# A change to a kernel

A Trainium2 kernel in Tile. Each change is traced through the code before it is run; then its result is given, and at the end why.

## The inputs

From the reference program:

~~~python
D_MODEL = 1024
BATCH = 1
SEQ = 1024
DEPTH = 1
PLE_DIM = 256
D_FF = 2816
EPS = 1e-6
GLA_HEADS = 4
GLA_DK = 128
GLA_DV = 256
GLA_LOWRANK = 16
GLA_TAU = 16.0
GLA_CHUNK = 64
DSA_HEADS = 8
DSA_LATENT = 128
IDX_HEADS = 8
IDX_DIM = 64
TOPK_MAX = 256
Q_BLOCK = 128
REL_BUCKETS = 32
REL_MAX_DIST = 128
IN_SIZES = (
    GLA_HEADS * GLA_DK,
    GLA_HEADS * GLA_DK,
    GLA_HEADS * GLA_DV,
    GLA_HEADS * GLA_DV,
    GLA_LOWRANK,
    DSA_HEADS * DSA_LATENT,
    DSA_LATENT,
    IDX_HEADS * IDX_DIM,
    IDX_DIM,
    IDX_HEADS,
    2 * D_MODEL,
)
D_IN = sum(IN_SIZES)
kernel_name = "gla_dsa_parallel_hybrid_macaron"
_drawn_inputs = setup_inputs
def setup_inputs(seed: int = 0) -> dict:
    key = jax.random.key(seed)
    ks = jax.random.split(key, 24)
    L, D, F = DEPTH, D_MODEL, D_FF
    def dense(k, shape, fan_in):
        return jax.random.normal(k, shape, jnp.float32) * (fan_in ** -0.5)
    def gain(k, shape):
        return 1.0 + 0.05 * jax.random.normal(k, shape, jnp.float32)
    return {
        "x": jax.random.normal(ks[0], (BATCH, SEQ, D), jnp.float32),
        "p": jax.random.normal(ks[1], (DEPTH, BATCH, SEQ, PLE_DIM), jnp.float32),
        "ffn1_norm": gain(ks[2], (L, D)),
        "ffn1_w_in": dense(ks[3], (L, D, 2 * F), D),
        "ffn1_w_out": dense(ks[4], (L, F, D), F),
        "mix_norm": gain(ks[5], (L, D)),
        "mix_w_in": dense(ks[6], (L, D, D_IN), D),
        "gla_alpha_w": dense(ks[7], (L, GLA_LOWRANK, GLA_HEADS * GLA_DK), GLA_LOWRANK),
        "gla_alpha_b": 0.1 * jax.random.normal(ks[8], (L, GLA_HEADS * GLA_DK), jnp.float32),
        "gla_out_norm": gain(ks[9], (L, GLA_HEADS * GLA_DV)),
        "gla_w_out": dense(ks[10], (L, GLA_HEADS * GLA_DV, D), GLA_HEADS * GLA_DV),
        "ckv_norm": gain(ks[11], (L, DSA_LATENT)),
        "dsa_w_out": dense(ks[12], (L, DSA_HEADS * DSA_LATENT, D), DSA_HEADS * DSA_LATENT),
        "rel_bias": 0.5 * jax.random.normal(ks[13], (REL_BUCKETS, DSA_HEADS), jnp.float32),
        "mix_w_out": dense(ks[14], (L, D, D), D),
        "ffn2_norm": gain(ks[15], (L, D)),
        "ffn2_w_in": dense(ks[16], (L, D, 2 * F), D),
        "ffn2_w_out": dense(ks[17], (L, F, D), F),
        "ple_norm": gain(ks[18], (L, D)),
        "ple_w_gate": dense(ks[19], (L, D, D), D),
        "ple_w_proj": dense(ks[20], (L, PLE_DIM, D), PLE_DIM),
        "final_norm": gain(ks[21], (D,)),
    }
def setup_inputs(seed=0):
    import zlib
    import numpy as np
    out = dict(_drawn_inputs(seed))
    spreads = {}
    factors = {'gla_alpha_b': 4.714,
     'gla_out_norm': 11.206,
     'ckv_norm': 8.0,
     'ffn2_norm': 3.299,
     'ple_norm': 55.328}
    for name, (base, spread) in spreads.items():
        noise = np.random.default_rng([zlib.crc32(name.encode()), seed]).standard_normal(out[name].shape)
        drawn = base * np.exp(spread * noise) if base else spread * noise
        out[name] = __import__('jax').numpy.asarray(drawn.astype(out[name].dtype))
    for name, factor in factors.items():
        out[name] = (out[name] * factor).astype(out[name].dtype)
    return out
~~~

## The kernel

This version passes the check below. Parts that the changes do not touch are left out, as marked.

~~~python
import math
from contextlib import ExitStack
import numpy as np
import concourse.bass as bass
import concourse.tile as tile
from concourse import mybir
F32 = mybir.dt.float32
FR = mybir.dt.float32r
U8 = mybir.dt.uint8
I32 = mybir.dt.int32
AF = mybir.ActivationFunctionType
ALU = mybir.AluOpType
AX = mybir.AxisListType
NOSYNC = mybir.DependencyInfo(mybir.DependencyClass.NoSync, mybir.DependencyReason.DATA)
PSUM = bass.MemoryType.PSUM
DRAM = bass.MemoryType.DRAM
P = 128
T = 1024
KD = 8
NF = 22
KP = KD // 2
FP = NF // 2
ROLE = (0, 2, 1, 3)
SETS = [(ROLE[r], list(range(r))) for r in (1, 2, 3)]
SETS += [(ROLE[k % 4], list(range(k, k + 4))) for k in range(FP - 4)]
SETS += [(ROLE[k % 4], list(range(k, FP))) for k in (FP - 3, FP - 1, FP - 2, FP - 4)]
EARLY = 3
TURN = [(i + 3) % FP for i in range(FP)]
PLAIN = 3
ORDER = (0, 1, 2, 3, 4, 5, 7, 6)
EPS = 1e-6
TOPK_PACE = 7.3
LAT_SHARE = 0.99
H = 4
LEVELS = (1, 2, 4, 8, 16, 32, 64)
AH = 8
SCALE = 128.0 ** -0.5
LOW31 = 2 ** 31 - 1
TINY = 2.0 ** -126
SIGNED = 6
TOPK_ROUND = 5.0
FUTURE = -2.0e38
NEG = -1.0e30
SEVEN = (1, 6, 7, 5, 4, 2, 3)
BLOCK = {1: 0, 2: 1, 4: 2, 5: 3, 6: 4, 7: 5, 3: 6}
G1, GM, G2, GP, GF, GO = (8 * i for i in range(6))
GAB, GCK, NG = 48, 52, 53
MISC, IQ, DKV, GQ, GK, GV, DQ, GR, GT = 0, 1, 5, 6, 10, 14, 22, 30, 38
def F(ap):
    return ap.bitcast(F32)
class Layer:
    def __init__(self, tc, a):
        self.tc, self.nc, self.a = tc, tc.nc, a
        self.pe = None
        self.te, self.ve, self.ac, self.pl = (_InOrder(tc, getattr(tc.nc, e)) for e in ("tensor", "vector", "scalar", "gpsimd"))
    def pool(self, name, bufs=1, side=None, space=None):
        kw = {}
        if space is not None:
            kw["space"] = space
        if space is not DRAM:
            kw["reuse_waits"] = "tile"
        if side is not None:
            kw["side"] = side
        cm = self.tc.tile_pool(name=name, bufs=bufs, **kw)
        return cm
    def unit(self, pool, tag, name, dtype=F32, bufs=None, shape=(P, T)):
        kw = {} if bufs is None else {"bufs": bufs}
        return pool.tile(list(shape), dtype, tag=tag, name=name, **kw)
    def banks(self, **tags):
        if self.pe is not None:
            self.pe.close()
        self.pe = ExitStack()
        self.pp = self.pe.enter_context(self.pool("ps" + "".join(tags), space=PSUM))
        self.tags = tags
        self.turn = {"d": 0, "s": 0}
    def psum(self, shape, dtype, tag=None, name=None):
        if tag in self.tags:
            return self.pp.tile(shape, dtype, tag=tag, name=name, bufs=self.tags[tag])
        more = {"d": "e", "s": "t"}[tag]
        own = {"d": 2, "s": 1}[tag]
        n = own + self.tags.get(more, 0)
        i = self.turn[tag]
        self.turn[tag] = (i + 1) % n
        if i < own:
            return self.pg.tile(shape, dtype, tag=tag, name=name, bufs=own)
        return self.pp.tile(shape, dtype, tag=more, name=name, bufs=self.tags[more])
    def weight(self, src, kt, small=None, ac=None, eng=None):
        nc = self.nc
        def tile_(tag, dtype):
            if small is not None:
                return small.tile([P, kt * P], dtype, tag="m", name=tag)
            return self.wp.tile([P, kt * P], dtype, tag=tag, name=tag, bufs=2)
        raw = tile_("wr", F32)
        nc.sync.dma_start(raw, src)
        wh = tile_("wh", FR)
        wl = tile_("wl", FR)
        (ac or nc.scalar).activation(wh, raw, AF.Copy)
        (eng or self.weng).tensor_tensor(wl, raw, F(wh), op=ALU.subtract)
        return wh, wl
    def dense(self, src, kt, xs, w=None, halves=(0, 1), te=None, mid=None, order=None):
        te = te or self.nc.tensor
        wh, wl = w or self.weight(src, kt)
        ps = {h: self.psum([P, 512], F32, tag="d", name="pd") for h in halves}
        for i, k in enumerate(order or range(kt)):
            self.products(te, ps, (wh, wl), k, xs[k], i == 0, i == kt - 1)
            if mid is not None and i == kt - 3:
                next(mid, None)
        return [(slice(h * 512, h * 512 + 512), ps[h]) for h in halves]
    def products(self, te, ps, w, k, x, first, last):
        (wh, wl), (xh, xl) = w, x
        ks = slice(k * P, (k + 1) * P)
        for ww, moving in ((wh, (xh, xl)), (wl, (xh,))):
            for h in ps:
                for v in moving:
                    te.matmul(ps[h], ww[:, ks], v[:, h * 512:h * 512 + 512],
                              start=first and ww is wh and v is xh, stop=last and ww is wl)
    def split(self, src, pool, tag, gain=None, ac=None, eng=None):
        ac, eng = ac or self.nc.scalar, eng or self.nc.vector
        xh = pool.tile([P, T], FR, tag=tag, name="xh")
        xl = pool.tile([P, T], FR, tag=tag, name="xl")
        if gain is None:
            ac.activation(xh, src, AF.Copy)
            eng.tensor_tensor(xl, src, F(xh), op=ALU.subtract)
        else:
            g = self.gains[:, gain:gain + 1]
            ac.activation(xh, src, AF.Copy, scale=g)
            eng.scalar_tensor_tensor(xl, src, g, F(xh), op0=ALU.mult, op1=ALU.subtract)
        return xh, xl
    def rfactor(self, ss, n, out, direct=True, c0=0, c1=8):
        for _ in self.rsteps(ss, n, out, self.nc.tensor, direct, c0, c1):
            pass
    def rsteps(self, ss, n, out, te, direct=True, c0=0, c1=8):
        nc = self.nc
        nb = c1 - c0
        r = self.rp.tile([P, 8], F32, tag="r8", name="r8", bufs=2)[:, :nb]
        for a in range(c0, c1, 4):
            pt = self.psum([P, 4, P], F32, tag="s", name="pstat")
            for c in range(4):
                te.transpose(pt[:, c, :], ss[:, (a + c) * P:(a + c + 1) * P], self.ident)
            nc.vector.tensor_reduce(r[:, a - c0:a - c0 + 4], pt, axis=AX.X, op=ALU.add)
        nc.vector.tensor_scalar(r, r, 1.0 / n, EPS, op0=ALU.mult, op1=ALU.add)
        nc.gpsimd.tensor_tensor(r, r, self.mhalf[:, :nb], op=ALU.pow)
        if direct:
            dg = ss[:, c0 * P:c1 * P]
            nc.vector.tensor_tensor(dg.rearrange("p (c t) -> p c t", c=nb),
                                    self.ident[:, None, :].broadcast_to([P, nb, P]),
                                    r[:, :, None].broadcast_to([P, nb, P]), op=ALU.mult)
            yield
            for a in range(0, nb * P, 512):
                ps = self.psum([P, 512], F32, tag="s", name="pr")
                te.matmul(ps, self.ones, dg[:, a:a + 512], start=True, stop=True)
                nc.scalar.activation(out[:, c0 * P + a:c0 * P + a + 512], ps, AF.Copy)
            return
        pt = self.psum([P, 512], F32, tag="s", name="pr")
        te.transpose(pt[:nb, :P], r, self.ident)
        rt = self.rp.tile([P, P], F32, tag="rt", name="rt", bufs=1)
        nc.vector.tensor_copy(rt[:nb, :], pt[:nb, :P])
        row = self.dr.tile([nb, P], F32, name="d_r")
        nc.sync.dma_start(row, rt[:nb, :])
        w = row[:, :]
        nc.sync.dma_start(out[:, c0 * P:c1 * P], bass.AP(w.tensor, w.offset, [[0, P], [1, nb * P]]))
    def sums7(self, src, plain):
        nc = self.nc
        raw = self.wp.tile([P, 8, P], F32, tag="wr", name="wr", bufs=2)
        nc.sync.dma_start(raw[:, :4, :].rearrange("p a b -> p (a b)"), src)
        if not plain:
            a21, a11, a12, a22, s1, s2, s3, s4 = (raw[:, i, :] for i in range(8))
            add, sub = ALU.add, ALU.subtract
            for o, x, y, op in ((s1, a21, a22, add), (s2, s1, a11, sub), (s3, a11, a21, sub), (s4, a12, s2, sub)):
                self.pl.tensor_tensor(o, x, y, op=op)
        return raw, slice(0, 4) if plain else slice(1, 8)
    def split7(self, raw, use):
        nc = self.nc
        n = use.stop - use.start
        wh = self.wp.tile([P, n, P], FR, tag="wh", name="wh", bufs=2)
        wl = self.wp.tile([P, n, P], FR, tag="wl", name="wl", bufs=2)
        self.ac.activation(wh, raw[:, use, :], AF.Copy)
        self.ve.tensor_tensor(wl, raw[:, use, :], F(wh), op=ALU.subtract)
        return wh, wl
    def seven(self, w, xs, ps, first, last):
        wh, wl = w
        for p in SEVEN:
            i, x = BLOCK[p], xs[p]
            for ww, half in ((wh, 0), (wh, 1), (wl, 0)):
                self.te.matmul(ps[p], ww[:, i, :], x[:, half * 512:half * 512 + 512],
                                      start=first and ww is wh and half == 0, stop=last and ww is wl)
    def start(self, w):
        raws = [self.sums7(w[0, kp], True) for kp in range(2)]
        ready = [self.split7(*r) for r in raws]
        self.first = [self.sums7(w[0, 2], True)], ready
        self.at = 3
    def part(self, src, pool, tag, eng):
        o = pool.tile([P, T], FR, tag=tag, name="xo")
        self.ac.activation(o[:, :512], src, AF.Copy)
        eng.tensor_tensor(o[:, 512:], src, F(o[:, :512]), op=ALU.subtract)
        return o
    def ffn(self, hs, xs, R, w_in, w_out, gain, gain2, d, pool, xa, follow, beside=None):
        nc = self.nc
        hid = d["hid"]
        R, rs = R
        lo, hi = slice(0, 512), slice(512, 1024)
        steps = [(w_in[f, kp], f < PLAIN) for f in range(NF) for kp in range(KP)]
        steps += [(w_out[n, TURN[i]], False) for n, pairs in SETS for i in pairs]
        raws, ready = self.first
        self.first, follow = [], list(follow)
        xin, ops, made = {}, {}, []
        def ahead():
            ready.append(self.split7(*raws.pop(0)))
            if steps[self.at:]:
                raws.append(self.sums7(*steps[self.at]))
                self.at += 1
        def m():
            return pool.tile([P, 512], F32, tag="m", name="m")
        def sums(b1, b2, eng):
            t1, t2, t3, t4 = m(), m(), m(), m()
            for e, o, x, y in ((self.ve, t1, b1[:, hi], b1[:, lo]), (self.pl, t3, b2[:, hi], b1[:, hi]),
                               (eng, t2, b2[:, hi], t1), (self.pl, t4, b2[:, lo], t2)):
                e.tensor_tensor(o, x, y, op=ALU.subtract)
            return t1, t2, t3, t4
        def load(src, *tiles):
            b = []
            for j in tiles:
                t = pool.tile([P, T], F32, tag="t", name="b")
                nc.sync.dma_start(t, src[j])
                b.append(t)
            return b
        def early(kp):
            b = []
            for j in (2 * kp, 2 * kp + 1):
                t = pool.tile([P, T], F32, tag="t", name="xs")
                self.ve.scalar_tensor_tensor(t, hs[j], self.gains[:, gain + j:gain + j + 1], R,
                                               op0=ALU.mult, op1=ALU.mult)
                nc.sync.dma_start(d["xn"][j], t)
                b.append(t)
            t1, t2, t3, t4 = sums(*b, self.pl)
            nc.sync.dma_start(d["t4"][kp], t4)
            yield
            xin[kp] = {p: self.part(t, pool, "xb", self.ve) for p, t in ((6, t2), (7, t3), (5, t1))}
        def late(kp):
            b1, b2 = load(d["xn"], 2 * kp, 2 * kp + 1)
            t4 = m()
            nc.sync.dma_start(t4, d["t4"][kp])
            for p, t in ((1, b1[:, lo]), (4, t4), (2, b2[:, lo]), (3, b2[:, hi])):
                xin[kp][p] = self.part(t, xa, "x", self.pl if p > 3 else self.ve)
        def parts(i, *todo):
            for p, t in todo:
                ops.setdefault(i, {})[p] = self.part(t, *((xa, "x") if p < 5 else (pool, "xb")), self.ve)
        def pairs():
            b1, t23 = load(hid, 2 * TURN[0]) + load(d["ts"], 0)
            for i in range(EARLY):
                j = 2 * TURN[i]
                t14, = load(d["ts"], 2 * i + 1)
                parts(i, (1, b1[:, lo]), (6, t23[:, lo]), (7, t23[:, hi]))
                yield i
                b2, = load(hid, j + 1)
                parts(i, (5, t14[:, lo]), (4, t14[:, hi]))
                yield i
                if i + 1 < EARLY:
                    b1, t23 = load(hid, 2 * TURN[i + 1]) + load(d["ts"], 2 * i + 2)
                else:
                    nx = load(hid, 2 * TURN[i + 1], 2 * TURN[i + 1] + 1)
                parts(i, (2, b2[:, lo]), (3, b2[:, hi]))
                yield i + 1
            for i in range(EARLY, FP):
                b1, b2 = nx
                t1, t2, t3, t4 = sums(b1, b2, self.ve)
                parts(i, (1, b1[:, lo]), (2, b2[:, lo]), (3, b2[:, hi]))
                yield i
                if i + 1 < FP:
                    nx = load(hid, 2 * TURN[i + 1], 2 * TURN[i + 1] + 1)
                parts(i, (6, t2), (7, t3), (5, t1), (4, t4))
                yield i + 1
        def banks(keys):
            return {p: self.psum([P, 512], F32, tag="d", name="pd") for p in keys}
        def combine(ps):
            m1, u2, u3 = m(), m(), m()
            self.ac.activation(m1, ps[1], AF.Copy)
            self.ve.tensor_tensor(u2, m1, ps[6], op=ALU.add)
            self.ve.tensor_tensor(u3, u2, ps[7], op=ALU.add)
            return m1, u2, u3
        for f in range(NF):
            for kp in range(KP):
                w = ready.pop(0)
                if f == PLAIN and kp == 0:
                    self.turn["d"] = 0
                if f < PLAIN:
                    if kp == 0:
                        ps = banks([(a, h) for a in range(2) for h in (lo, hi)])
                    for i in range(2):
                        for a in range(2):
                            blk = ((1, 2), (0, 3))[a][i]
                            xh, xl = xs[2 * kp + i]
                            for ww, moving in ((w[0], (xh, xl)), (w[1], (xh,))):
                                for h in (lo, hi):
                                    for x in moving:
                                        self.te.matmul(ps[a, h], ww[:, blk, :], x[:, h],
                                                         start=(kp == 0 and i == 0 and ww is w[0] and x is xh),
                                                         stop=(kp == KP - 1 and i == 1 and ww is w[1]))
                else:
                    if kp == 0:
                        ps = banks(SEVEN)
                    self.seven(w, xin[kp], ps, kp == 0, kp == KP - 1)
                if f == 0 and kp >= 2:
                    next(rs, None)
                if kp == KP - 1:
                    g = pool.tile([P, T], F32, tag="t", name="g")
                    u = pool.tile([P, T], F32, tag="t", name="u")
                    if f < PLAIN:
                        for a, t in enumerate((g, u)):
                            for h in (lo, hi):
                                self.ve.tensor_tensor(t[:, h], ps[a, h], R[:, h], op=ALU.mult)
                    else:
                        m1, u2, u3 = combine(ps)
                        self.ve.tensor_tensor(u[:, hi], u3, ps[5], op=ALU.add)
                        self.ve.tensor_tensor(g[:, hi], u2, ps[5], op=ALU.add)
                        self.ve.tensor_tensor(u[:, lo], u3, ps[4], op=ALU.add)
                        self.ve.tensor_tensor(g[:, lo], m1, ps[2], op=ALU.add)
                        self.ve.tensor_tensor(g[:, hi], g[:, hi], ps[3], op=ALU.add)
                ahead()
                if kp == KP - 1:
                    self.ac.activation(g, g, AF.Silu)
                    self.ve.scalar_tensor_tensor(u, u, 0.5, g, op0=ALU.mult, op1=ALU.mult)
                    nc.sync.dma_start(hid[f], u)
                    if f % 2 and f // 2 in TURN[:EARLY]:
                        i = TURN.index(f // 2)
                        t1, t2, t3, t4 = sums(before, u, self.pl)
                        for x, t in enumerate((t2, t3, t1, t4)):
                            nc.sync.dma_start(d["ts"][2 * i + x // 2][:, (lo, hi)[x % 2]], t)
                    before = u
                if f == PLAIN - 2:
                    made.append(early(kp))
                    next(made[-1])
                if made and (f > PLAIN - 2 or kp):
                    next(made.pop(0), None)
                if f == PLAIN - 1:
                    late(kp)
                if f == NF - 1:
                    if kp == 0:
                        feed, free = pairs(), 4
                    now = next(feed)
        for n, ks in SETS:
            h1, h2 = hs[2 * n], hs[2 * n + 1]
            last = n == KP - 1 and ks[-1] == FP - 1
            if last:
                xs, take, R, rs = self.norm(hs, xa, gain2, pool, True)
            for i in ks:
                if i == ks[0]:
                    ps = banks(SEVEN)
                self.seven(ready.pop(0), ops[i], ps, i == ks[0], i == ks[-1])
                if i == ks[-1]:
                    m1, u2, u3 = combine(ps)
                    for t, p in ((h2[:, hi], 5), (h1[:, hi], 5), (h2[:, lo], 4), (h1[:, lo], 2), (h1[:, hi], 3)):
                        self.ve.tensor_tensor(t, t, ps[p], op=ALU.add)
                if raws:
                    ahead()
                elif follow:
                    self.first.append(self.weight(follow.pop(0), KD, ac=self.ac, eng=(self.ve, self.pl)[len(self.first)]))
                if i == ks[-1]:
                    own = self.ve if last else self.pl
                    for t, x, e in ((h2[:, hi], u3, self.pl), (h2[:, lo], u3, own),
                                    (h1[:, lo], m1, own), (h1[:, hi], u2, own)):
                        e.tensor_tensor(t, t, x, op=ALU.add)
                if i == ks[0] and len(ks) == 4:
                    free = i + 5
                if now < free:
                    now = next(feed, FP)
                if last:
                    for j in ORDER[2 * (i - ks[0]):2 * (i - ks[0]) + 2]:
                        take(j)
                    if i == FP - 2 and beside is not None:
                        beside()
        return xs, R, rs
    def norm(self, hs, xs_pool, gain, tpool, ordered):
        nc = self.nc
        ve, ac, pl = (self.ve, self.ac, self.pl) if ordered else (nc.vector, nc.scalar, nc.gpsimd)
        xs = [None] * KD
        parts = [self.unit(self.rp, "ss", "ss", bufs=1), self.unit(tpool, "t", "ss")]
        R = self.unit(self.rp, "R", "R", bufs=1)
        def take(j):
            xs[j] = self.split(hs[j], xs_pool, "x", gain + j, ac, ve)
            ss = parts[j % 2]
            if j < 2:
                ac.activation(ss, hs[j], AF.Square)
            else:
                sq = self.unit(tpool, "t", "sq")
                ac.activation(sq, hs[j], AF.Square)
                (ve if j > 5 else pl).tensor_tensor(ss, ss, sq, op=ALU.add)
            if xs.count(None) == 0:
                ve.tensor_tensor(parts[0], parts[0], parts[1], op=ALU.add)
        return xs, take, R, self.rsteps(parts[0], T, R, self.te)
    def run(self):
        tc, nc, a = self.tc, self.nc, self.a
        es = ExitStack()
        cp = es.enter_context(self.pool("const"))
        self.rp = cp
        self.pg = es.enter_context(self.pool("psg", space=PSUM))
        self.dr = dr = es.enter_context(self.pool("dr", space=DRAM))
        self.weng = nc.vector
        d = {}
        for nm, n in (("h", 8), ("q", 4), ("k", 4), ("v", 8), ("sgr", 8), ("dq", 8), ("gate", 16),
                      ("og", 16), ("od", 16), ("hid", NF), ("xn", KD)):
            d[nm] = [dr.tile([P, T], F32, name=f"d_{nm}{i}") for i in range(n)]
        d["t4"] = [dr.tile([P, 512], F32, name=f"d_t4{i}") for i in range(KP)]
        d["ts"] = [dr.tile([P, T], F32, name=f"d_ts{i}") for i in range(2 * EARLY)]
        d["dkv"] = dr.tile([P, T], F32, name="d_dkv")
        d["bias"] = dr.tile([P, AH, 256], F32, name="d_bias")
        d["rel"] = dr.tile([AH, 384], F32, name="d_rel")
        self.banks(e=5)
        ew = ExitStack()
        self.wp = ew.enter_context(self.pool("w1", side="right"))
        ex = ExitStack()
        xp = ex.enter_context(self.pool("x", bufs=16, side="right"))
        ef = ExitStack()
        fp = _Tagged(ef.enter_context(self.pool("f1")), {"xb": 12, "t": 4, "m": 7})
        self.gains = cp.tile([P, NG], F32, name="gains")
        nc.sync.dma_start(self.gains, a["gains"])
        self.start(a["w1i"])
        hs = []
        for j in range(KD):
            hj = self.unit(fp, f"h{j}", f"h{j}")
            nc.sync.dma_start(hj, a["xT"][j])
            hs.append(hj)
        self.ident = cp.tile([P, P], F32, name="ident")
        nc.sync.dma_start(self.ident, a["consts"][:, 0:128])
        self.ones = cp.tile([P, P], F32, name="ones")
        nc.vector.memset(self.ones, 1.0)
        self.mhalf = cp.tile([P, 8], F32, name="mhalf")
        nc.vector.memset(self.mhalf, -0.5)
        xs, take, R, rs = self.norm(hs, xp, G1, fp, False)
        for j in range(KD):
            take(j)
        xs, R, rs = self.ffn(hs, xs, (R, rs), a["w1i"], a["w1o"], G1, GM, d, fp, xp, (a["wm"][MISC], a["wm"][IQ]))
        for j in range(KD):
            nc.sync.dma_start(d["h"][j], hs[j])
        ef.close()
        self.banks(e=2, t=3)
        ek = ExitStack()
        mk = ek.enter_context(self.pool("mk"))
        em = ExitStack()
        mv = em.enter_context(self.pool("mv"))
        self.mixer_in(xs, (R, rs), d, mk, mv)
        self.banks(qk=3, pv=1, t=1)
        ea = ExitStack()
        at = ea.enter_context(self.pool("at"))
        gates = self.project([(GT + i, d["gate"][i], AF.Sigmoid) for i in range(16)], xs, R, mv)
        self.weave(self.latent(d, mk, at), gates, LAT_SHARE)
        ea.close()
        em.close()
        ex.close()
        ek.close()
        self.banks(e=5)
        self.weng = nc.vector
        ex = ExitStack()
        xp = ex.enter_context(self.pool("x2", bufs=16, side="right"))
        ey = ExitStack()
        yp = ey.enter_context(self.pool("y", bufs=16))
        hp = ey.enter_context(self.pool("h2"))
        em = ExitStack()
        mg = _Tagged(em.enter_context(self.pool("mg")), {"t": 3})
        hs = self.mixer_out(d, mg, xp, yp, hp)
        em.close()
        ex.close()
        ef = ExitStack()
        fp = _Tagged(ef.enter_context(self.pool("f2")), {"xb": 12, "t": 4, "m": 7})
        self.weng = nc.vector
        xs, take, R, rs = self.norm(hs, yp, G2, fp, False)
        for j in range(KD):
            take(j)
        self.start(a["w2i"])
        pxs = []
        def embedding():
            for j in range(2):
                pj = self.unit(fp, "t", "pj")
                nc.sync.dma_start(pj, a["pT"][j])
                pxs.append(self.split(pj, fp, "xb"))
        xs, R, rs = self.ffn(hs, xs, (R, rs), a["w2i"], a["w2o"], G2, GP, d, fp, yp, (a["wpg"][0], a["wpg"][1]),
                             embedding)
        ss = self.unit(fp, "xb", "ss")
        Rf = self.unit(fp, "xb", "Rf")
        for half in range(2):
            cs = slice(half * 512, half * 512 + 512)
            def gate(n):
                return self.dense(a["wpg"][n], KD, xs, halves=(half,))[0][1]
            def proj(n, te=None):
                return self.dense(None, 2, pxs, w=self.weight(a["wpp"][n], 2, fp), halves=(half,), te=te)[0][1]
            done = []
            if half == 0:
                ws = [self.first.pop(0) for _ in range(2)]
                pgs = [{0: self.psum([P, 512], F32, tag="d", name="pd")} for _ in ws]
                for i, k in enumerate(ORDER[:6]):
                    self.products(self.te, pgs[0], ws[0], k, xs[k], i == 0, False)
                pps = [proj(0, self.te)]
                for i, k in enumerate(ORDER[:6]):
                    self.products(self.te, pgs[1], ws[1], k, xs[k], i == 0, False)
                pps.append(proj(1, self.te))
                for n in range(2):
                    for k in ORDER[6:]:
                        self.products(self.te, pgs[n], ws[n], k, xs[k], False, k == ORDER[-1])
                next(rs)
                pps.append(proj(2, self.te))
                pgs.append({0: self.dense(a["wpg"][2], KD, xs, halves=(0,), te=self.te, mid=rs)[0][1]})
                done = [(pp, pg[0]) for pp, pg in zip(pps, pgs)]
            for n in range(KD):
                pg, pp = done.pop(0)[::-1] if done else (gate(n), proj(n))
                t = self.unit(fp, "t", "t1")
                g, y = t[:, :512], t[:, 512:]
                nc.vector.tensor_tensor(g, pg, R[:, cs], op=ALU.mult)
                nc.scalar.activation(g, g, AF.Sigmoid)
                nc.vector.tensor_tensor(y, pp, g, op=ALU.mult)
                h = hs[n][:, cs]
                nc.vector.tensor_tensor(h, h, y, op=ALU.add)
                if n == 0:
                    nc.scalar.activation(ss[:, cs], h, AF.Square)
                else:
                    nc.scalar.activation(g, h, AF.Square)
                    nc.vector.tensor_tensor(ss[:, cs], ss[:, cs], g, op=ALU.add)
            self.rfactor(ss, T, Rf, c0=4 * half, c1=4 * half + 4)
            for n in range(KD):
                h = hs[n][:, cs]
                nc.vector.scalar_tensor_tensor(h, h, self.gains[:, GF + n:GF + n + 1], Rf[:, cs],
                                               op0=ALU.mult, op1=ALU.mult)
                nc.sync.dma_start(a["out"][n][:, cs], h)
        ef.close()
        ey.close()
        ew.close()
        self.pe.close()
        es.close()
    def weave(self, first, second, share):
        c1 = c2 = 0.0
        while True:
            if c2 * share <= c1 * (1 - share):
                got = next(second, None)
                if got is not None:
                    c2 += got
                    continue
                c2 = math.inf
            got = next(first, None)
            if got is None:
                break
            c1 += got
        for _ in second:
            pass
    def mixer_in(self, xs, R, d, mk, mv):
        nc, a = self.nc, self.a
        wm = a["wm"]
        R, rs = R
        cm = mk.tile([P, P], F32, name="cm")
        nc.sync.dma_start(cm, a["consts"][:, 256:384])
        self.m1 = mk.tile([P, 256], F32, name="m1")
        nc.sync.dma_start(self.m1, a["consts"][:, 384:640])
        eg = ExitStack()
        mi = eg.enter_context(self.pool("mi"))
        ei = ExitStack()
        mx = ei.enter_context(self.pool("mx"))
        def proj(i, **kw):
            return self.dense(wm[i], KD, xs, **kw)
        first = [proj(MISC, te=self.te, w=self.first.pop(0), order=ORDER)]
        next(rs)
        first.append(proj(IQ, te=self.te, w=self.first.pop(0), mid=rs))
        self.weng = nc.vector
        self.misc = misc = mi.tile([P, T], F32, name="misc")
        for hs, pm in first[0]:
            nc.vector.tensor_tensor(misc[:, hs], pm, R[:, hs], op=ALU.mult)
        zero = mv.tile([P, T], F32, tag="ev", name="zero", bufs=2)
        nc.vector.memset(zero, 0.0)
        kst = mx.tile([P, T], FR, name="kst")
        kz0 = mx.tile([P, T], FR, name="kz0")
        kz1 = mx.tile([P, T], FR, name="kz1")
        klo = mx.tile([P, T], FR, tag="rl", name="klo", bufs=2)
        lo, hi = slice(0, 64), slice(64, 128)
        nc.scalar.activation(kst[lo], misc[lo], AF.Copy)
        nc.scalar.activation(kz0[lo], misc[lo], AF.Copy)
        nc.scalar.activation(kz0[hi], zero[hi], AF.Copy)
        nc.scalar.activation(kz1[lo], zero[lo], AF.Copy)
        nc.vector.tensor_tensor(klo[lo], misc[lo], F(kst[lo]), op=ALU.subtract)
        nc.sync.dma_start(F(kst[hi]), F(klo[lo]))
        nc.sync.dma_start(F(kz1[hi]), F(kz0[lo]))
        iw = mx.tile([P, 8, 8], F32, name="iw")
        sc = [None, None] + [mk.tile([P, (b + 1) * P], F32, name=f"sc{b}") for b in range(2, 8)]
        self.sc = sc
        def index_query(n):
            q = mv.tile([P, T], F32, tag="ev", name="iq", bufs=2)
            for hs, pq in proj(IQ + n) if n else first[1]:
                nc.vector.tensor_tensor(q[:, hs], pq, R[:, hs], op=ALU.mult)
            qh = [mx.tile([P, T], FR, tag="qh", name="qh", bufs=4) for _ in range(2)]
            ql = mx.tile([P, T], FR, tag="ql", name="ql", bufs=2)
            nc.scalar.activation(qh[0][lo], q[lo], AF.Copy)
            nc.scalar.activation(qh[1][hi], q[hi], AF.Copy)
            nc.vector.tensor_tensor(ql[lo], q[lo], F(qh[0][lo]), op=ALU.subtract)
            nc.vector.tensor_tensor(ql[hi], q[hi], F(qh[1][hi]), op=ALU.subtract)
            nc.sync.dma_start(F(qh[0][hi]), F(qh[0][lo]))
            nc.sync.dma_start(F(qh[1][lo]), F(qh[1][hi]))
            return qh, ql
        def index_score(n, qh, ql):
            for b in range(2, 8):
                nk = (b + 1) * P
                bs = slice(b * P, (b + 1) * P)
                for i in range(2):
# ... lines 599 to 607 left out
                    r = mx.tile([P, T], F32, tag="rl", name="relu", bufs=2)
# ... lines 609 to 626 left out
        dkv = mv.tile([P, T], F32, tag="ev", name="dkv", bufs=2)
# ... lines 628 to 642 left out
        for t, _ in enumerate(self.project(todo, xs, R, mv)):
            while spent < TOPK_PACE * (t + 1):
                got = next(rounds, None)
                if got is None:
# ... lines 647 to 654 left out
    def topk(self, sc, cm, mv):
# ... lines 656 to 658 left out
        def small(name, dtype=F32):
            return mv.tile([P, 6], dtype, name=f"k_{name}")
# ... lines 661 to 663 left out
        junk = [mv.tile([P, T], U8, name=f"k_junk{i}") for i in range(2)]
# ... lines 665 to 685 left out
        def update(bit, signed):
            c = slice(SIGNED - 2, 6) if signed else slice(0, SIGNED - 2)
            ve.tensor_tensor(t[:, c], s[:, c], thr[:, c], op=ALU.is_ge)
            ve.tensor_scalar(inc[:, c], t[:, c], -2.0 ** 31 if bit == 31 else 2.0 ** bit, None, op0=ALU.mult)
            ve.tensor_tensor(key[:, c], key[:, c], inc[:, c], op=ALU.bitwise_or)
            if bit == 31:
                ve.tensor_scalar(flip[:, c], key[:, c], 31, None, op0=ALU.arith_shift_right)
                ve.tensor_scalar(flip[:, c], flip[:, c], LOW31, None, op0=ALU.bitwise_xor)
                ve.tensor_scalar(flip[:, c], flip[:, c], LOW31 if signed else -2 ** 31, None,
                                 op0=ALU.bitwise_and if signed else ALU.bitwise_or)
# ... lines 696 to 706 left out
        lo, up = small("lo", I32), small("up", I32)
        nc.vector.tensor_scalar(lo, key, 0xffff, None, op0=ALU.bitwise_and)
        nc.vector.tensor_scalar(up, key, 16, None, op0=ALU.logical_shift_right)
        nc.vector.tensor_scalar(lo, lo, 1, None, op0=ALU.add)
        nc.vector.tensor_scalar(cand, lo, 16, None, op0=ALU.logical_shift_right)
        nc.vector.tensor_tensor(up, up, cand, op=ALU.add)
        nc.vector.tensor_scalar(lo, lo, 0xffff, None, op0=ALU.bitwise_and)
        nc.vector.tensor_scalar(up, up, 16, None, op0=ALU.logical_shift_left)
        nc.vector.tensor_tensor(cand, lo, up, op=ALU.bitwise_or)
# ... lines 716 to 731 left out
        for b in bl:
            n, c = (b + 1) * P, slice(b - 2, b - 1)
            le = junk[:, :n]
            eq, cum = (mv.tile([P, T], F32, tag="ev", name=nm, bufs=2)[:, :n] for nm in ("eq", "cum"))
# ... lines 736 to 743 left out
    def project(self, todo, xs, R, mv):
        nc = self.nc
        for w, dst, kind in todo:
            z = mv.tile([P, T], F32, tag="ev", name="z", bufs=2)
# ... lines 748 to 756 left out
    def gla(self, d, gp):
        nc, a = self.nc, self.a
        c8 = "p (c t) -> p c t"
        lm = gp.tile([P, len(LEVELS), 64], U8, name="lm")
        lf = gp.tile([P, len(LEVELS) * 64], F32, tag="A", name="lf", bufs=1)
        nc.sync.dma_start(lf, a["consts"][:, 1024:])
        nc.vector.tensor_copy(lm, lf.rearrange("p (l t) -> p l t", t=64))
        aw = gp.tile([P, H * P], F32, name="aw")
        nc.sync.dma_start(aw, a["alpha_w"])
        BUFS = {"e": 3, "X": 2, "o": 2}
        def u(tag, shape=(P, T), dtype=F32):
            return gp.tile(list(shape), dtype, tag=tag, name=f"g_{tag}", bufs=BUFS.get(tag, 1))
        def quarters(n=P):
            for g in range(2):
                yield slice(g * 4, g * 4 + 4), self.psum([P, 4, n], F32, tag="s", name="pq"), range(4 * g, 4 * g + 4)
        for h in range(H):
# ... lines 773 to 790 left out
            V = u("V", shape=(P, 8, 256))
# ... lines 792 to 799 left out
            A = u("A", shape=(P, 8, P))
# ... lines 801 to 806 left out
            for li, m in enumerate(LEVELS):
                nn = T // (2 * m)
                v3 = lambda t: t.rearrange("p (n j) -> p n j", j=2 * m)
                E, X = u("e"), u("X")
# ... lines 811 to 829 left out
            dec = gp.tile([P, 8], F32, tag="dec", name="dec", bufs=2)
# ... lines 831 to 845 left out
            S = u("S", shape=(P, 8, 256))
# ... lines 847 to 890 left out
    def latent(self, d, mk, at):
        nc, a = self.nc, self.a
        BUFS = {"l": 5, "pt": 4, "q": 4, "ct": 2}
        def u(tag, shape=(P, T), dtype=F32):
            return at.tile(list(shape), dtype, tag=tag, name=f"a_{tag}", bufs=BUFS.get(tag, 1))
# ... lines 896 to 899 left out
        J = u("l")[:, :P]
# ... lines 901 to 906 left out
        X = u("pt", shape=(P, 4, 256))
# ... lines 908 to 927 left out
        ckh = at.tile([P, 8, P], FR, name="ckh")
        ckl = at.tile([P, 8, P], FR, name="ckl")
# ... lines 930 to 938 left out
        for pair in range(AH // 2):
            qs = []
            bias = at.tile([P, 2, 256], F32, tag="bias", name="bias", bufs=2)
# ... lines 942 to 946 left out
            for b in range(8):
# ... lines 948 to 951 left out
                for i in range(2):
# ... lines 953 to 962 left out
                    nm = at.tile([P, 256], F32, tag="nm", name="nm", bufs=4)
# ... lines 964 to 967 left out
                    st = at.tile([P, 6], F32, tag="st", name="st", bufs=4)
# ... lines 969 to 991 left out
                for s0 in range(0, b + 1, 4):
                    s1 = min(s0 + 4, b + 1)
                    ph = u("pt", shape=(P, 4, 256), dtype=FR)
                    pl = u("pt", shape=(P, 4, 256), dtype=FR)
                    for s in range(s0, s1, 2):
                        e = min(s + 2, s1) - s
# ... lines 998 to 1003 left out
                        nc.scalar.activation(ph[:, xs, :], src, AF.Copy)
                        nc.vector.tensor_tensor(pl[:, xs, :], src, F(ph[:, xs, :]), op=ALU.subtract)
                    for s in range(s0, s1):
                        x = s - s0
                        nc.tensor.matmul(pv[:, :256], ckh[:, s, :], ph[:, x, :], start=(s == 0), stop=False)
                        nc.tensor.matmul(pv[:, :256], ckh[:, s, :], pl[:, x, :], start=False, stop=False)
                        nc.tensor.matmul(pv[:, :256], ckl[:, s, :], ph[:, x, :], start=False, stop=(s == b))
                oh = at.tile([P, 256], FR, tag="oh", name="oh", bufs=2)
                ol = at.tile([P, 256], FR, tag="ol", name="ol", bufs=2)
# ... lines 1013 to 1019 left out
    def reload(self, src, pool):
        nc = self.nc
        xs = []
        for j in range(KD):
            xh = pool.tile([P, T], FR, tag="x", name="xh")
            xl = pool.tile([P, T], FR, tag="x", name="xl")
            nc.sync.dma_start(F(xh), src[2 * j])
            nc.sync.dma_start(F(xl), src[2 * j + 1])
            xs.append((xh, xl))
        return xs
    def mixer_out(self, d, mg, xp, yp, hp):
# ... lines 1031 to 1033 left out
        for n in range(KD):
            g = mg.tile([P, T], F32, tag="t", name="g")
            nc.sync.dma_start(g, d["gate"][n])
            y = hp.tile([P, T], F32, tag=f"h{n}", name=f"y{n}")
# ... lines 1038 to 1041 left out
        for n in range(KD):
            g = mg.tile([P, T], F32, tag="t", name="g")
# ... lines 1044 to 1049 left out
        for n in range(KD):
            h = hp.tile([P, T], F32, tag=f"h{n}", name=f"hm{n}")
# ... lines 1052 to 1056 left out
class _InOrder:
    def __init__(self, tc, eng):
        self.tc, self.eng, self.last = tc, eng, None
    def __getattr__(self, name):
        def call(*args, **kw):
            ins = getattr(self.eng, name)(*args, **kw)
            if self.last is not None:
                self.tc.add_manual_dep(ins.ins, self.last, NOSYNC, reason="program order")
            self.last = ins.ins.name
            return ins
        return call
class _Tagged:
    def __init__(self, pool, bufs):
        self.p, self.b = pool, bufs
    def tile(self, shape, dtype, tag=None, name=None, bufs=None):
        return self.p.tile(shape, dtype, tag=tag, name=name, bufs=bufs or self.b.get(tag, 1))
def _bucket(dist):
    d = np.maximum(dist, 0)
    ratio = np.maximum(d, 1).astype(np.float32) / np.float32(16)
    large = 16 + (np.log(ratio) / np.float32(math.log(8.0)) * np.float32(16)).astype(np.int32)
    return np.where(d < 16, d, np.minimum(large, 31))
# ... lines 1078 to 1093 left out
def _tiles(w, n):
    kt = w.shape[0] // P
    return np.ascontiguousarray(w.reshape(kt, P, n, P).transpose(2, 1, 0, 3).reshape(n, P, kt * P))
def _blocks(w, kp, n, pairs):
    w = w.reshape(kp, 2, P, 2, n, P) if pairs == "far" else w.reshape(kp, 2, P, n, 2, P).transpose(0, 1, 2, 4, 3, 5)
    w = w.transpose(4, 0, 2, 3, 1, 5)
    w = np.stack([w[:, :, :, 1, 0], w[:, :, :, 0, 0], w[:, :, :, 0, 1], w[:, :, :, 1, 1]], axis=3)
    return np.ascontiguousarray(w).reshape(n, kp, P, 4 * P)
def _cols(v):
    return v.reshape(-1, P).T
# ... lines 1104 to 1132 left out
def kernel(**inputs):
# ... lines 1134 to 1137 left out
    aps = {n: nc.dram_tensor(n, v.shape, mybir.dt.from_np(v.dtype), kind="ExternalInput").ap()
           for n, v in arrays.items()}
    aps["out"] = nc.dram_tensor("out", (KD, P, T), F32, kind="ExternalOutput").ap()
# ... lines 1141 to 1146 left out
~~~

## The check

Each version is built for the chip and then run in the instruction-level simulator with its race detector on. The run must end, and the outputs must be finite and agree with the reference within bounds. A version can fail by a data race, a semaphore race, a deadlock, NaN or inf, wrong values, a read of memory that it has not written, or a refusal by the build. The simulator fills memory that was never written with NaN and refuses most reads of bytes that still belong to an earlier tile. Tile gives a tile its slot at its first write; tiles of one tag take their slots in the order in which the code first writes them, while other ready work may be reordered; a deadlock over slots is found when the kernel is built. The race detector takes semaphore waits and drains, with what follows from them, as order. Queue order serves between TensorE's matmuls and transposes, except in the row-tile case below; on another engine it does not order a compute instruction's write after an earlier compute instruction's read, whatever the distance. It also counts as data races, when nothing orders them, two engines on one PSUM bank and 32-partition quadrant, reads included; two matmuls from different row tiles of one tiling mode into one bank and quadrant; and two Pool instructions in which different Q7 cores both read or both write the same 16 partitions, the cores being counted from each operand's start partition. A wait on an engine's compute instruction covers its earlier compute instructions. Most reads of SBUF or PSUM bytes last written under another tensor's name are refused, padding included.

## Change 1, to the kernel above

~~~diff
--- before.py
+++ after.py
@@ -26,10 +26,10 @@
 SETS += [(ROLE[k % 4], list(range(k, FP))) for k in (FP - 3, FP - 1, FP - 2, FP - 4)]
 EARLY = 3
 TURN = [(i + 3) % FP for i in range(FP)]
-PLAIN = 3
+PLAIN = 2
 ORDER = (0, 1, 2, 3, 4, 5, 7, 6)
 EPS = 1e-6
-TOPK_PACE = 7.3
+TOPK_PACE = 7.0
 LAT_SHARE = 0.99
 H = 4
 LEVELS = (1, 2, 4, 8, 16, 32, 64)
~~~

### Trace

1. Hunks.
- `PLAIN` 3 to 2: moves the switch from four-block products to `seven`, the trips of `early`/`late`, the `plain` flag of `steps`, and the reset of `self.turn["d"]`. Touches tags "x" (16 slots), "xb" (12), "t" (4), "m" (7), "wr"/"wh"/"wl" (2 each), PSUM "d" (2) and "e" (5), `d["xn"]`, `d["t4"]`.
- `TOPK_PACE` 7.3 to 7.0: alters how many top-k rounds are emitted per projection step.

2. Weights. `start` preloads `w[0, 0..2]` as plain and `self.at = 3`. Are flag and use consistent? `steps` uses `f < PLAIN`, the same test as the consumer, so f=0,1 get 4 blocks and f=2 onward 7 blocks.

3. Schedule. `early` runs at f = PLAIN-2 = 0, `late` at f=1, first `seven` at f=2.
- f0 kp0: early(0) first half; `(f > 0 or kp)` is false, no pop.
- kp1: early(1) first half, pop 0, `xin[0]` made. kp2, kp3 likewise give `xin[1]`, `xin[2]`.
- f1 kp0: pop 3 gives `xin[3]`, then `late(0)`; `late(kp)` always finds `xin[kp]`.
Counts are unchanged: 12 "xb" tiles, and two sets of `sums` live at once.

4. "x" slots. `late(kp)` at f=1 takes 4 slots; the 16 hold `xs`. `xs[2kp]`, `xs[2kp+1]` (4 tiles) are last read by the f=1, kp matmuls, traced just before. That closes, since f=1 is now the last plain pass.

5. PSUM turn. n = 2+5 = 7. f0 takes indices 0-3 (d, d, e, e), f1 takes 4,5,6,0 (e, e, e, d). At f=2 kp0 the turn resets and 7 banks are taken: d, d, e x5. All earlier tiles are released by the `R` multiplies at f1 kp3, traced earlier. The first `before` use (f=7, as TURN[:3] = 3,4,5) does not depend on `PLAIN`.

6. The moved read of `R`. `early` has `scalar_tensor_tensor(t, hs[j], gains, R, ...)`. Who writes `R`? `norm` allocates `self.unit(self.rp, "R", "R", bufs=1)` and returns the generator `self.rsteps(parts[0], T, R, self.te)` unstarted. In `ffn` it advances only at `if f == 0 and kp >= 2: next(rs, None)`.
- f0 kp2: runs transposes, reduce, pow, `dg`, and stops at `yield`.
- f0 kp3: runs the `ones` matmuls and `nc.scalar.activation(out[:, ...], ps, AF.Copy)`, the only writes of `R`.
In `run`, nothing calls `next(rs)` between `norm(hs, xp, G1, fp, False)` and the first `ffn`; only `take(j)` runs there.

7. Order of tracing. With PLAIN=3, `early(0)` came at f1 kp0, after the writes at f0 kp3. With PLAIN=2, `next(made[-1])` at f0 kp0 traces two full [128,1024] reads of `R` three trips before its first write; kp1 and kp2 add four more. Only early(3), at kp3, follows the write. Tile derives dependencies from access history in trace order, so these six reads have no producer to wait on, and the later write counts as a write after them. In the first `ffn` the "R" slot in the const pool has had no earlier tile: the bytes were never written, and the tile has no slot until its first write. In the second `ffn`, the same reads would meet bytes of the earlier `R` tile.

8. Consequence if the reads execute. The fill is NaN, which goes to `d["xn"][0..5]`, `d["t4"][0..2]` and `xin[0..2]`, then into `seven` at f=2 and every `hid[f]`, f ≥ 2. The unwritten read itself comes first. How the builder treats a read of a tile with no prior write is not settled by the printed lines, and the Trainium skill does not say; a refusal at build remains possible.

9. Could a deadlock come earlier? The `R` write at kp3 waits on VectorE reads that need `hs`, gains and "t" slots. "t" has 4 slots, one held by `parts[1]`; each `sq` and `parts[1]` are released inside `take`, traced before `ffn`. early(0) takes two, freed by `sums` and the `xn` DMAs. At kp3 `g`, `u` take two and early(3) two more, which is 4. In "m", early(1)'s first three tiles fill 7 slots; its `t4` needs one, and early(0)'s `t4` is released by its DMA. No slot cycle shows.

10. `TOPK_PACE`. The loop `while spent < TOPK_PACE * (t + 1)` emits slightly fewer rounds per step. The lines that drain the remaining rounds (mixer_in 647-654, most of topk) are left out, so this hunk is not judged; it executes after the first `ffn` in any case.

11. Forecast. The read of `R` at f0 kp0, traced ahead of its only writer, is present on every schedule and is met first, in the first `ffn`. NaN in the outputs lies downstream of it, and a build refusal or slot deadlock would rest on unknown builder behaviour. The version should fail by a read of memory never written.

Verdict before the run: it reads memory that it has not written, or goes out of bounds (chance of passing: 2 in 100).

### Result

The version read memory that it had not written, or went out of bounds.

~~~text
RuntimeError: Attempt to read data for sbuf tensor R_246 (id: 27) accessed memory that's uninitialized
~~~

## Trying a fix

Steps 6 and 7 found it: `R_246` is the tile `R` from `norm`, which `early(0)` reads at f=0, kp=0 before `rsteps` writes it. A repair must trace `early` after that write; moving it to `PLAIN - 1` does so without bringing the norm's matmuls forward.

~~~diff
--- before.py
+++ after.py
@@ -328,5 +328,5 @@
                             nc.sync.dma_start(d["ts"][2 * i + x // 2][:, (lo, hi)[x % 2]], t)
                     before = u
-                if f == PLAIN - 2:
+                if f == PLAIN - 1:
                     made.append(early(kp))
                     next(made[-1])
~~~

`early` now starts at f=1, after `R` is complete. The existing pop finishes it in the same trip, before `late(kp)` fills `xin[kp]`. Each trip takes four "t", five "m" and three "xb" tiles; all twelve "xb" fit, and slots taken again have their readers traced earlier. Risks are a slot cycle at kp=3, where `g` and `u` join, rounding from one more `seven` pass before top-k, and the left-out drain behind `TOPK_PACE`. A pass is likelier. Chance of passing: 83 in 100.

The patched version passed the check.

The run confirms that `early` at `PLAIN - 1` reads a written `R`, and that `PLAIN = 2` with `TOPK_PACE = 7.0` passes together; neither was tested alone, and the patched version was not run on a chip. It cures the fault; `early` and `late` now share the trips of f=1, where the kernel above started `early` one pass before `late`. Calling `next(rs, None)` twice before `early(0)` is another possible mend, which was not run. The forecast's drain was a guess at left-out lines.

## Why change 1 failed

A tile must be written, in traced order, before it is read. The code shows where this was broken: `norm` returns `rsteps` unstarted, and `ffn` advances it only under `if f == 0 and kp >= 2: next(rs, None)`. Before the change `PLAIN = 3` started `early` at f=1, after both steps.

On a chip, by the code, whatever bytes are read as `R` would scale values that feed `seven` for every f ≥ 2 (not run).

The trace in hindsight. Steps 6 and 7 decided it, and they hold.

The result settles the doubt of step 8: the build accepted the kernel, and the simulator refused the read itself. It also bears out the conclusion of step 9, since the build found no slot deadlock. Step 10 rested on left-out lines; the patched version keeps `TOPK_PACE = 7.0` and passes, so that value is no second fault for this check. Step 7's remark on the second `ffn` was not tested by the failing run, which stopped in the first.

To carry over. When a constant shifts the loop trip at which a stage starts, list the tiles that stage reads and find the trip at which each is first written, including writes that sit after a `yield` and are traced only by a later `next()`.
